# A change to a kernel

A Trainium2 kernel in Tile. Each change is traced through the code before it is run; then its result is given, and at the end why.

## The inputs

From the reference program:

~~~python
D_MODEL = 1024
BATCH = 1
SEQ = 256
DEPTH = 2
HEAD_DIM = 64
A_HEADS = 8
A_KV = 2
B_HEADS = 8
B_KV = 2
C_HEADS = 16
D_FF = 2816
GRID_W = 64
Q_BLOCK = 128
WINDOW = 128
NA_KH = 8
NA_KW = 16
ROPE_THETA = 10000.0
EPS = 1e-6
EVEN_IN = (A_HEADS + 2 * A_KV + B_HEADS + 2 * B_KV) * HEAD_DIM
EVEN_OUT = (A_HEADS + B_HEADS) * HEAD_DIM
ODD_IN = 3 * C_HEADS * HEAD_DIM
ODD_OUT = C_HEADS * HEAD_DIM
NEG_INF = -1e30
kernel_name = "hybrid_axial_window_neighbourhood_encoder"
_drawn_inputs = setup_inputs
def setup_inputs(seed: int = 0) -> dict:
    key = jax.random.key(seed)
    ks = iter(jax.random.split(key, 32))
    f32 = jnp.float32
    n_even = (DEPTH + 1) // 2
    n_odd = DEPTH // 2
    def w(shape, fan_in):
        return jax.random.normal(next(ks), shape, f32) * (fan_in ** -0.5)
    def gain(shape):
        return 1.0 + 0.1 * jax.random.normal(next(ks), shape, f32)
    return {
        "x": jax.random.normal(next(ks), (BATCH, SEQ, D_MODEL), f32),
        "ffn1_norm": gain((DEPTH, D_MODEL)),
        "ffn1_w_gate": w((DEPTH, D_MODEL, D_FF), D_MODEL),
        "ffn1_w_up": w((DEPTH, D_MODEL, D_FF), D_MODEL),
        "ffn1_w_down": w((DEPTH, D_FF, D_MODEL), D_FF),
        "mix_norm": gain((DEPTH, D_MODEL)),
        "ffn2_norm": gain((DEPTH, D_MODEL)),
        "ffn2_w_gate": w((DEPTH, D_MODEL, D_FF), D_MODEL),
        "ffn2_w_up": w((DEPTH, D_MODEL, D_FF), D_MODEL),
        "ffn2_w_down": w((DEPTH, D_FF, D_MODEL), D_FF),
        "even_w_in": w((n_even, D_MODEL, EVEN_IN), D_MODEL),
        "a_q_norm": gain((n_even, HEAD_DIM)),
        "a_k_norm": gain((n_even, HEAD_DIM)),
        "b_sink": 0.5 * jax.random.normal(next(ks), (n_even, B_HEADS), f32),
        "even_w_out": w((n_even, EVEN_OUT, D_MODEL), EVEN_OUT),
        "odd_w_qkv": w((n_odd, D_MODEL, ODD_IN), D_MODEL),
        "c_rel_bias": 0.1 * jax.random.normal(next(ks), (n_odd, C_HEADS, 2 * NA_KH - 1, 2 * NA_KW - 1), f32),
        "odd_w_out": w((n_odd, ODD_OUT, D_MODEL), ODD_OUT),
        "final_norm": gain((D_MODEL,)),
    }
def setup_inputs(seed=0):
    import zlib
    import numpy as np
    out = dict(_drawn_inputs(seed))
    spreads = {}
    factors = {'a_q_norm': 7.02, 'a_k_norm': 7.752, 'b_sink': 42.889, 'c_rel_bias': 3.317}
    for name, (base, spread) in spreads.items():
        noise = np.random.default_rng([zlib.crc32(name.encode()), seed]).standard_normal(out[name].shape)
        drawn = base * np.exp(spread * noise) if base else spread * noise
        out[name] = __import__('jax').numpy.asarray(drawn.astype(out[name].dtype))
    for name, factor in factors.items():
        out[name] = (out[name] * factor).astype(out[name].dtype)
    return out
~~~

## The kernel

This version passes the check below. Parts that the changes do not touch are left out, as marked.

~~~python
from contextlib import ExitStack
from functools import partial
import numpy as np
import concourse.bass as bass
import concourse.tile as tile
from concourse import mybir
F32 = mybir.dt.float32
F32R = mybir.dt.float32r
BF16 = mybir.dt.bfloat16
AF = mybir.ActivationFunctionType
ALU = mybir.AluOpType
AX = mybir.AxisListType
PSUM = bass.MemoryType.PSUM
P = 128
T = 256
NT = 2
D = 1024
KD = D // P
FF = 2816
HD = 64
GRID_W = 64
ROWS = T // GRID_W
EPS = 1e-6
THETA = 10000.0
NEG = -1e30
SCALE = HD ** -0.5
FF_CHUNKS = [512, 512, 512, 512, 384, 384]
DOWN = {
    0: "p0 s1 p2 s3 p4 s5 p6 s7 p8 p9 p10",
    2: "p0 s1 p2 s3 p5 p4 s7 p10 s8 p6 p9",
    3: "p0 s1 p2 s3 s5 p4 p7 p10 s8 p6 p9",
    5: "p0 s1 p2 s3 s5 p4 s7 s8 p10 p6 p9",
}
FIT = {"wp": 7, "sum": 3}
RAWS = 3
RATE = {0: 0.58, 2: 0.58, 3: 0.53, 5: 0.63}
DOWN_RATE = {0: 1.22, 2: 1.2, 3: 1.2, 5: 1.2}
ENDS = {0: [0.42, 0], 2: [0.3, 1], 3: [0.35, 0], 5: [0.4, 0]}
EVEN_RATE = [0.38, 0.48, 0.48, 0.48, 0.5]
ODD_RATE = [0.51, 0.41, 0.51, 0.49, 0.51, 0.39, 0.49, 0.51]
HELD = 2
X_WAIT = 5
R_WAIT = 7
GLU_WAIT = 5
NAT_WAIT = 2
ROPE_WAIT = [3, 3]
KB_WAIT = {
    "a": [6, 6],
    "b": [5, 7],
}
KA_WAITS = [[2, 5], [0, 5]]
QA_WAIT = [9, 9]
ROWS, ROWS_WAIT = 4, 30
BIAS_WAIT, BIAS_GAP = 4, [0, 3]
EVEN_GAP = {
    "a": [2, 2, 2, 2, 2, 2, 2, 2],
    "b": [2, 2, 2, 2, 2, 2, 3, 2],
}
ODD_GAP = [[7, 4, 4, 4, 4, 4, 4, 4], [3, 3, 5, 3, 3, 3, 5, 4]]
EVEN_WAITS = {
    "a": [[2, 3, 4, 0], [0, 3, 3, 1, 1, 1], [2, 3, 4, 0], [0, 3, 3, 1, 1, 0], [2, 3, 4, 0], [0, 3, 3, 1, 0, 0], [1, 3, 3, 0], [1, 3, 3, 1, 3, 0]],
    "b": [[1, 3, 3, 0], [0, 3, 2, 0, 0, 2], [1, 3, 2, 0], [0, 3, 0, 0, 3, 2], [2, 3, 2, 2], [0, 3, 2, 0, 0, 1], [0, 3, 2, 0], [0, 2, 2, 0, 0, 1]],
}
ODD_WAITS = [
    [[2, 4, 5, 4], [4, 5, 5, 3, 1, 2], [2, 4, 5, 4], [2, 5, 5, 5, 1, 2], [2, 4, 5, 4], [2, 6, 3, 3, 1, 2], [2, 4, 7, 4], [2, 4, 6, 3, 0, 2]],
    [[0, 2, 4, 4], [4, 3, 3, 5, 0, 3], [0, 4, 4, 4], [4, 3, 3, 6, 0, 2], [0, 4, 4, 6], [4, 2, 3, 5, 0, 2], [0, 4, 4, 4], [4, 2, 1, 5, 0, 0]],
]
WARM = 4
FILL = 2
SQ_WAIT = [10, 13]
AHEAD_START = 8
FIRST = [1, 1, 2, 2, 2]
FILLER = 128
HALF = [slice(0, HD), slice(HD, P)]
ROW = 224
BANKS = {"pj": 2, "s": 3, "o": 1, "tp": 2}
ORDERED = {
    mybir.EngineType.PE, mybir.EngineType.Activation, mybir.EngineType.DVE, mybir.EngineType.SP, mybir.EngineType.Pool
}
class Split:
    def __init__(self, raw, uses, first=False, narrow=False, kind="wp", then=None):
        self.raw, self.first, self.narrow, self.kind, self.then = raw, first, narrow, kind, then
        n = raw.shape[1]
        self.left = sum(uses[i % len(uses)] for i in range(n))
        self.parts, self.made = None, 0
    def step(self):
        return 1 if self.narrow else self.raw.shape[1]
class Piece:
    def __init__(self, split, i):
        self.split, self.i, self.w = split, i, split.raw.shape[-1]
def constants():
    f = np.float32
    def angles(pos, dim):
        inv = f(THETA) ** (-np.arange(0, dim, 2, dtype=f) / f(dim))
        a = pos.astype(f)[:, None] * inv[None, :]
        return np.cos(a), np.sin(a)
    pos = np.arange(T)
    c1, s1 = angles(pos, HD)
    cr, sr = angles(pos // GRID_W, HD // 2)
    cc, sc = angles(pos % GRID_W, HD // 2)
    ax_c = np.concatenate([cr, cr, cc, cc], 1)
    ax_s = np.concatenate([-sr, sr, -sc, sc], 1)
    ro_c = np.concatenate([c1, c1], 1)
    ro_s = np.concatenate([-s1, s1], 1)
    tab = np.stack([ax_c, ax_s, ro_c, ro_s, ro_c * f(SCALE), ro_s * f(SCALE)], 1)
    tab = tab.reshape(NT, P, 6, HD).transpose(1, 0, 2, 3).reshape(P, NT * 6 * HD)
    ident = np.eye(P, dtype=f)
    q = np.arange(P)[:, None]
    k = np.arange(P)[None, :]
    far0 = np.where(k <= q, f(0), f(NEG))
    far1 = np.where(k >= q, f(0), f(NEG))
    col = np.arange(GRID_W)
    start = np.clip(col - 8, 0, GRID_W - 16)
    inside = (col[None, :] >= start[:, None]) & (col[None, :] < start[:, None] + 16)
    near = np.where(inside, f(0), f(NEG))
    near = np.concatenate([near, near], 0)[:, ::-1]
    mats = np.concatenate([ident, near], 1)
    far = np.concatenate([far0, far1], 1)
    return {
        "c_tab": np.ascontiguousarray(tab.astype(f)),
        "c_mats": np.ascontiguousarray(mats.astype(f)),
        "c_far": np.ascontiguousarray(far.astype(f)),
    }
def pairs(stage):
    return [({"p": "plain", "s": "strassen"}[o[0]], int(o[1:])) for o in DOWN[stage].split()]
class Stage:
    def __init__(self, n):
        self.n, self.hT, self.r = n, [[], []], [None, None]
class Trunk:
    def __init__(self, ctx, tc, a, out):
        self.ctx, self.tc, self.nc, self.a, self.out = ctx, tc, tc.nc, a, out
        pool = lambda name, bufs, **kw: ctx.enter_context(tc.tile_pool(name=name, bufs=bufs, **kw))
        self.one = pool("one", 1)
        self.ph = None
        self.raw = pool("raw", RAWS)
        self.wp = pool("wp", FIT["wp"])
        self.two = pool("two", 2)
        self.acc = pool("acc", 1, space=PSUM)
        self.n = 0
        self.rate = RATE[0]
        self.tasks, self.last, self.last_v, self.late = [], [], [EPS] * NT, []
        self.units, self.whole, self.queue, self.due, self.half = self.plan(), [], [], 0, None
        self.live = {kind: 0 for kind in FIT}
    def name(self, s):
        self.n += 1
        return f"{s}_{self.n}"
    def bank(self, tag):
        return self.acc.tile([P, 512], F32, tag=tag, name=self.name(tag), bufs=BANKS[tag])
    def t(self, shape, tag, bufs=1, dtype=F32):
        return self.ph.tile(shape, dtype, tag=tag, name=self.name(tag), bufs=bufs)
    def little(self, shape, tag, bufs=1):
        return self.two.tile(shape, F32, tag=tag, name=self.name(tag), bufs=bufs)
    def phase(self, body, *args):
        with self.tc.tile_pool(name=self.name("phase"), bufs=1, reuse_waits="tile") as self.ph:
            body(*args)
    def spawn(self, gen, wait=0):
        task = [wait, gen]
        self.tasks.append(task)
        return task
    def start(self, gen):
        task = self.spawn(gen)
        self.step(task)
        return task
    def step(self, task):
        try:
            task[0] = next(task[1])
        except StopIteration:
            self.tasks.remove(task)
            task[1] = None
    def finish(self, task):
        while task[1] is not None:
            self.tick(False)
    def tick(self, supply=True):
        self.low()
        for task in list(self.tasks):
            task[0] -= 1
            if task[0] <= 0 and task[1] is not None:
                self.step(task)
        if supply:
            self.due += self.rate
            n = self.whole[0].step() if self.whole else 1
            if self.due >= n and self.room():
                self.due = min(self.due - n, n)
                self.supply()
    def room(self):
        if not self.whole:
            return False
        split = self.whole[0]
        return split.made > 0 or self.live[split.kind] < FIT[split.kind]
    def plan(self):
        a = self.a
        def columns(w2d, spans, units=None, kind="narrow"):
            w = sum(n for _, n in spans)
            k = 0
            for nk in units or (4, 4):
                pieces, o = [], 0
                for c0, n in spans:
                    src = w2d[k * P : (k + nk) * P, c0 : c0 + n].rearrange("(k p) n -> p k n", p=P)
                    pieces.append(((slice(0, P), slice(0, nk), slice(o, o + n)), src))
                    o += n
                yield pieces, nk, w, [2], kind
                k += nk
        def ffn(n, l, stage):
            c0 = 0
            for w in FF_CHUNKS:
                first = stage == 0 and c0 == 0
                yield from columns(a[n + "_w_gate"][l], [(c0, w)], FIRST if first else None, "narrow" if first else "wide")
                yield from columns(a[n + "_w_up"][l], [(c0, w)], None, "wide")
                c0 += w
            for i, (kind, pair) in enumerate(pairs(stage)):
                src = a[n + "_w_down"][l][2 * pair * P : 2 * (pair + 1) * P, :].rearrange("(k p) n -> p k n", p=P)
                uses = [2, 3 if stage == 5 and i >= len(pairs(stage)) - HELD else 2]
                yield [(slice(0, P), src)], 2, D, uses, "wide" if kind == "plain" else kind
        def even():
            w_in, w_out = a["even_w_in"][0], a["even_w_out"][0]
            for spans in ([(512, 256), (1280, 256)], [(768, 512)], [(0, 512)]):
                yield from columns(w_in, spans)
            for g in (1, 0):
                for nh in range(2):
                    pieces = []
                    for s in range(2):
                        r0 = g * 512 + s * 256
                        src = w_out[r0 : r0 + 256, nh * 512 : nh * 512 + 512].rearrange("(j p) n -> p j n", p=HD)
                        pieces.append((slice(64 * s, 64 * s + 64), src))
                    yield pieces, 4, 512, [2], "narrow"
        def odd():
            w_qkv, w_out = a["odd_w_qkv"][0], a["odd_w_out"][0]
            for g in range(2):
                for i in (1, 0, 2):
                    yield from columns(w_qkv, [(i * D + g * 512, 512)])
            for g in range(2):
                for nh in range(2):
                    src = w_out[g * 512 : g * 512 + 512, nh * 512 : nh * 512 + 512].rearrange("(j p) n -> p j n", p=P)
                    yield [(slice(0, P), src)], 4, 512, [2], "narrow"
# ... lines 235 to 240 left out
    def load(self):
# ... lines 242 to 245 left out
        if nk * w > 512:
            raw = self.raw.tile([P, nk, w], F32, tag="raw", name=self.name("raw"))
# ... lines 248 to 252 left out
        if kind == "strassen":
            self.coming(self.strassen(raw, halves))
        else:
            views = [halves(raw[:, k, :]) for k in range(nk)] if w == D else [raw[:, k : min(k + 2, nk), :] for k in range(0, nk, 2)]
            self.coming([Split(view, uses, n == 0, kind == "narrow") for n, view in enumerate(views)])
    def coming(self, splits):
        self.whole += splits
        self.queue += [Piece(split, i) for split in splits for i in range(split.raw.shape[1])]
    def strassen(self, raw, halves):
        add = lambda o, x, y: self.nc.vector.tensor_tensor(o, x, y, op=ALU.add)
        first, second = halves(raw[:, 0, :]), halves(raw[:, 1, :])
        b21, b22, b11, b12 = (t[:, i, :] for t in (first, second) for i in range(2))
        two = self.t([P, 2, 512], "two")
        flat = raw.rearrange("p k n -> p (k n)")
        def all_sums():
            add(two, second[:, 1:2, :].to_broadcast([P, 2, 512]), halves(flat[:, 512:1536]))
            add(b12, two[:, 1, :], b22)
            add(b11, b12, b21)
        return [
            Split(second[:, 0:1, :], [1], True, then=all_sums),
            Split(first, [1]),
            Split(two, [1], kind="sum"),
            Split(second, [1], kind="sum"),
        ]
    def supply(self):
        self.low()
        if not self.whole:
            return
        split = self.whole[0]
        _, a, w = split.raw.shape
        if split.parts is None:
            if split.first:
                self.load()
            if split.kind == "wp":
                split.parts = [self.wp.tile([P, 2, 512], F32R, tag=n, name=self.name(n)) for n in ("hi", "lo")]
            else:
                split.parts = [self.t([P, 2, 512], n, FIT["sum"], F32R) for n in ("shi", "slo")]
            split.parts = [t[:, :a, :w] for t in split.parts]
            self.live[split.kind] += 1
        sl = slice(split.made, split.made + split.step())
        self.high_part(split.parts[0][:, sl], split.raw[:, sl])
        split.made = sl.stop
        self.half = (split, sl)
        if split.made == a:
            self.whole.pop(0)
    def low(self, eng=None):
        if self.half is None:
            return
        split, sl = self.half
        self.half = None
        hi, lo = split.parts
        self.low_part(lo[:, sl], split.raw[:, sl], hi[:, sl], eng)
        if split.then is not None:
            split.then()
            split.then = None
    def take(self, n):
        while len(self.queue) < n:
            self.load()
        got, self.queue = self.queue[:n], self.queue[n:]
        return got
    def mm(self, ps, lh, piece, first, last, sl=slice(None), on=False):
        split = piece.split
        while split.made <= piece.i:
            self.supply()
        if self.half is not None and self.half[0] is split and self.half[1].stop > piece.i:
            self.low()
        (h, l), (wh, wl) = lh, (t[:, piece.i, sl] for t in split.parts)
        mm = partial(self.nc.tensor.matmul, skip_group_check=on)
        mm(ps, h, wh, start=first, stop=False)
        mm(ps, h, wl, start=False, stop=False)
        mm(ps, l, wh, start=False, stop=last)
        split.left -= 1
        self.live[split.kind] -= split.left == 0
        self.tick()
    def high_part(self, hi, src):
        self.nc.scalar.activation(hi, src, AF.Copy)
    def low_part(self, lo, src, hi, eng=None):
        (eng or self.nc.vector).tensor_tensor(lo, src, hi.bitcast(F32), op=ALU.subtract)
    def rstd(self, ss, n, width):
        nc = self.nc
        v = self.two.tile([P, 16], F32, tag="var", name=self.name("var"))
        nc.vector.tensor_scalar(v[:, :n], ss, 1.0 / width, EPS, op0=ALU.mult, op1=ALU.add)
        r = self.two.tile([P, 16], F32, tag=f"rstd{n}", name=self.name("rstd"), bufs=4)
        nc.gpsimd.tensor_tensor(r[:, :n], v[:, :n], self.mhalf[:, :n], op=ALU.pow)
        return r
    def row_rstd(self, tt, dest):
        nc = self.nc
        ss = self.two.tile([P, 2], F32, tag="ss", name=self.name("ss"))
        for i in range(2):
            sq = self.one.tile([P, 512], F32, tag="sq", name=self.name("sq"))
            nc.scalar.activation(sq, self.x[tt][:, i * 512 : i * 512 + 512], AF.Square, accum_out=ss[:, i : i + 1])
            yield 1
        s = self.two.tile([P, 1], F32, tag="s1", name=self.name("s1"))
        nc.vector.tensor_tensor(s, ss[:, 0:1], ss[:, 1:2], op=ALU.add)
        dest[tt] = self.rstd(s, 1, D)[:, 0:1]
    def part_h(self, tb, tt, i, k, j):
        hi = self.one.tile([P, P], F32R, tag=f"hT{tt}{k}h", name=self.name("th"))
        lo = self.one.tile([P, P], F32R, tag=f"hT{tt}{k}l", name=self.name("tl"))
        gain = self.gains[:, i * KD + k : i * KD + k + 1]
        self.nc.scalar.activation(hi, tb[:, j * P : j * P + P], AF.Copy, scale=gain)
        return hi, lo
    def part_l(self, tb, tt, i, k, j, hl):
        gain = self.gains[:, i * KD + k : i * KD + k + 1]
        self.nc.vector.scalar_tensor_tensor(
            hl[1], tb[:, j * P : j * P + P], gain, hl[0].bitcast(F32), op0=ALU.mult, op1=ALU.subtract
        )
    def prepare(self, tt, i, half, dest):
        nc = self.nc
        tb = self.bank("tp")
        for j in range(4):
            b = half * 4 + j
            nc.tensor.transpose(tb[:, j * P : (j + 1) * P], self.x[tt][:, b * P : (b + 1) * P], self.ident)
        yield 1
        his = [self.part_h(tb, tt, i, half * 4 + j, j) for j in range(4)]
        yield 1
        for j, hl in enumerate(his):
            self.part_l(tb, tt, i, half * 4 + j, j, hl)
        dest += his
    def ready(self, tt):
        while len(self.now.hT[tt]) < KD:
            self.tick(False)
        return self.now.hT[tt]
    def rstd_of(self, tt):
        while self.now.r[tt] is None:
            self.tick(False)
        return self.now.r[tt]
    def turned(self, src, n=4):
        tb = self.bank("tp")
        for i in range(n):
            self.nc.tensor.transpose(tb[:, i * P : (i + 1) * P], src[:, i * P : (i + 1) * P], self.ident)
        return tb
    def split_psum(self, tb, n, tag, dest):
        hi = self.t([P, n, P], f"{tag}h", 1, F32R)
        lo = self.t([P, n, P], f"{tag}l", 1, F32R)
        flat = lambda t: t.rearrange("p a b -> p (a b)")
        self.high_part(flat(hi), tb[:, : n * P])
        yield 1
        self.low_part(flat(lo), tb[:, : n * P], flat(hi))
        dest += [(hi[:, i, :], lo[:, i, :]) for i in range(n)]
    def stack_q(self, tb, tag, bufs, dest):
        X = [self.t([P, 4 * P], f"{tag}{s}", bufs, F32R) for s in range(2)]
        for s in range(2):
            self.high_part(X[s][HALF[s]], tb[HALF[s]])
        yield 1
        for s in range(2):
            self.low_part(X[s][HALF[1 - s]], tb[HALF[s]], X[s][HALF[s]])
        dest += [[X[s][:, b * P : b * P + P] for s in range(2)] for b in range(4)]
    def stack_k(self, tb, Z, X):
        for s in range(2):
            self.high_part(Z[s][HALF[s]], tb[HALF[s]])
        yield 1
        for s in range(2):
            self.nc.gpsimd.tensor_copy(X[s][HALF[1 - s]], Z[s][HALF[s]].bitcast(F32))
            self.low_part(X[s][HALF[s]], tb[HALF[s]], Z[s][HALF[s]])
    def keys_tiles(self, shape, name, bufs=1):
        Z, X = ([self.t(shape, f"{name}{kind}{s}", bufs, F32R) for s in range(2)] for kind in "zx")
        for s in range(2):
            self.nc.gpsimd.memset(Z[s][HALF[1 - s]].bitcast(F32), 0.0)
        return Z, X
    def project(self, hT, pieces, tag):
        ps = self.bank(tag)
        n = len(pieces)
        for k in range(n):
            self.mm(ps[:, : pieces[k].w], hT[k], pieces[k], k == 0, k == n - 1)
        return ps
    def add_to_x(self, tt, sl, ps, scale, last=True):
        nxt = self.next
        if nxt.n < 6:
            yield 1
        x = self.x[tt][:, sl.start : sl.start + ps.shape[-1]]
        self.nc.vector.scalar_tensor_tensor(x, ps, scale, x, op0=ALU.mult, op1=ALU.add)
        if last:
            self.after(tt, sl, nxt)
    def first_gates(self, W):
        nc, now = self.nc, self.now
        ps = [self.bank("s") for _ in range(NT)]
        turned = []
        def turn(j):
            banks = [self.bank("pj" if j % 2 else "tp") for _ in range(NT)]
            for tt in range(NT):
                for i in range(2):
                    k = 2 * j + i
                    nc.tensor.transpose(banks[tt][:, i * P : i * P + P], self.x[tt][:, k * P : k * P + P], self.ident)
            return banks
        def parts(j, banks):
            for i in range(2):
                self.supply()
                if i == 0 and j == 0:
                    now.hT = [[self.part_h(banks[tt], tt, 0, 0, 0)] for tt in range(NT)]
                self.low(nc.gpsimd if i == 1 else nc.vector)
            for i in range(2):
                k = 2 * j + i
                for tt in range(NT):
                    if k > 0:
                        now.hT[tt].append(self.part_h(banks[tt], tt, 0, k, i))
                    self.part_l(banks[tt], tt, 0, k, i, now.hT[tt][k])
        banks = turn(0)
        for _ in range(FILL):
            self.warm()
        parts(0, banks)
        self.due = -AHEAD_START * RATE[0]
        for tt in range(NT):
            self.spawn(self.row_rstd(tt, now.r), SQ_WAIT[tt])
        for k in range(KD):
            for tt in range(NT):
                self.mm(ps[tt], now.hT[tt][k], W[k], k == 0, k == KD - 1)
            if k % 2 == 0 and k + 2 < KD:
                parts(k // 2 + 1, turn(k // 2 + 1))
        return ps
    def ffn(self):
        nc = self.nc
        self.rate = RATE[self.now.n]
        gT = [{}, {}]
        down = pairs(self.now.n)
        tasks = []
        paired = {2 * pair: [] for kind, pair in down if kind == "strassen"}
        sums = {}
        def silu(tt, w, g, s):
            yield 1
            nc.scalar.activation(s[:, :w], g[:, :w], AF.Silu, scale=self.rstd_of(tt))
        def glu(tt, f0, w, u, s):
            yield 1
            m = self.t([P, 512], "glu", 2)
            nc.vector.scalar_tensor_tensor(m[:, :w], u[:, :w], self.now.r[tt], s[:, :w], op0=ALU.mult, op1=ALU.mult)
            yield GLU_WAIT
            n = w // P
            tb = self.turned(m, n)
            yield 1
            pairs = [f for f in range(f0, f0 + n) if f in paired and f + 1 < f0 + n]
            parts = []
            for f in pairs:
                yield from quarters(tt, f, tb, f - f0)
            if tt == 1 and f0 + n - 2 in pairs:
                n -= 1
            yield from self.split_psum(tb, n, f"g{tt}_{f0}_", parts)
            for j, part in enumerate(parts):
                gT[tt][f0 + j] = part
            for f in pairs if tt == 1 else []:
                yield from sums_of(f)
        def quarters(tt, f, tb, at):
            block = lambda i: tb[:, (at + i) * P : (at + i + 1) * P]
            if tt == 0:
                paired[f] = self.t([P, 4, P], "quarters")
                nc.scalar.activation(paired[f][:, 0:2, :].rearrange("p a b -> p (a b)"), tb[:, at * P : (at + 2) * P], AF.Copy)
                return
            q = paired[f]
            nc.scalar.activation(q[:, 2, :], block(0), AF.Copy)
            yield 1
            nc.vector.tensor_tensor(
                q[:, 3:1:-1, :], block(1).unsqueeze(1).to_broadcast([P, 2, P]), q[:, 1:3, :], op=ALU.subtract
            )
        def sums_of(f):
            k = paired[f]
            nc.vector.tensor_tensor(k[:, 1, :], k[:, 2, :], k[:, 1, :], op=ALU.subtract)
            nc.vector.tensor_tensor(k[:, 0, :], k[:, 1, :], k[:, 0, :], op=ALU.add)
            yield 1
            hi, lo = (self.t([P, 4, P], f"k{f}{p}", 1, F32R) for p in "hl")
            self.high_part(hi, k)
            yield 1
            self.low_part(lo, k, hi)
            sums[f] = [(hi[:, i, :], lo[:, i, :]) for i in (3, 2, 1, 0)]
        f0 = 0
        for ci, w in enumerate(FF_CHUNKS):
            G = self.take(KD)
            S = []
            if self.now.n + ci == 0:
                both = self.first_gates(G)
            for tt in range(NT):
                g = both[tt] if self.now.n + ci == 0 else self.project(self.ready(tt), G, "s")
                S.append(self.t([P, 512], "silu", 2))
                self.start(silu(tt, w, g, S[tt]))
            U = self.take(KD)
            for tt in range(NT):
                u = self.project(self.now.hT[tt], U, "pj")
                tasks.append(self.start(glu(tt, f0, w, u, S[tt])))
            f0 += w // P
        W = {}
        parts = [[slice(0, 512), slice(512, 1024)] for _ in range(NT)]
        if self.next.n == 6:
            self.last_gain = self.t([P, D], "last_gain")
            self.nc.sync.dma_start(self.last_gain, self.a["final_norm"].partition_broadcast(P))
            parts[1] = [slice(0, 512), slice(512, 896), slice(896, 1024)]
        Y = [[self.bank(("o", "pj")[i] if tt == 0 else "s") for i in range(2)] for tt in range(NT)]
        begun = set()
        def use(f, tt, sl, last=False, to=None):
            while f not in gT[tt]:
                self.tick(False)
            i = sl.start // 512
            at = slice(sl.start % 512, (sl.stop - 1) % 512 + 1)
            if to is not None:
                self.mm(to, gT[tt][f], W[f][i], f == held[0], last, at)
                return
            self.mm(Y[tt][i][:, at], gT[tt][f], W[f][i], (tt, i) not in begun, last, at)
            begun.add((tt, i))
        M = {}
        def seven(pair, first, last):
            b11, b21, b22, t7, t5, t8, t6 = self.take(7)
            if first:
                for task in tasks:
                    self.finish(task)
                self.rate = DOWN_RATE[self.now.n]
            f = 2 * pair
            while f not in sums:
                self.tick(False)
            def temp(name, tag, lh, piece):
                if first:
                    M[name] = self.bank(tag)
                self.mm(M[name], lh, piece, first, last)
# ... lines 561 to 568 left out
        def combine():
            op = nc.vector.scalar_tensor_tensor
            x = lambda tt, i: self.x[tt][:, i * 512 : i * 512 + 512]
            more = lambda o, y: nc.vector.tensor_tensor(o, o, y, op=ALU.add)
            yield 1
            c = self.t([P, 512], "silu", 2)
            nc.scalar.activation(c, M["1"], AF.Copy, scale=0.5)
            op(x(0, 0), M["1"], 0.5, x(0, 0), op0=ALU.mult, op1=ALU.add)
            yield 1
            v = self.t([P, 512], "silu", 2)
            op(v, M["6"], 0.5, c, op0=ALU.mult, op1=ALU.add)
            yield 1
            w = self.t([P, 512], "glu", 2)
            op(w, M["7"], -0.5, v, op0=ALU.mult, op1=ALU.add)
            yield 1
            y = self.t([P, 512], "silu", 2)
            op(y, M["5"], 0.5, v, op0=ALU.mult, op1=ALU.subtract)
            yield 1
            more(x(0, 1), y)
            z = self.t([P, 512], "glu", 2)
            yield 1
            op(z, M["5"], 0.5, w, op0=ALU.mult, op1=ALU.subtract)
            yield 1
            more(x(1, 0), w)
# ... lines 593 to 595 left out
        for i, (kind, pair) in enumerate(down[:-HELD]):
            if kind == "strassen":
                seven(pair, i == order[0], i == order[-1])
                if i == order[-1]:
                    self.start(combine())
                    self.rate, self.due = ENDS[self.now.n]
                continue
            for f in (2 * pair, 2 * pair + 1):
# ... lines 604 to 610 left out
        held = [f for _, pair in down[-HELD:] for f in (2 * pair, 2 * pair + 1)]
        for f in held:
            W[f] = self.take(2)
        for tt in range(NT):
# ... lines 615 to 619 left out
    def attend(self, qT, has_q, kT, v, has_v, tag, dest, gap, waits, norm, sink=None, bias=None, scale=None):
        nc = self.nc
        pT, sums, exs = {}, {}, {}
        def pair(tt, b0, s):
# ... lines 624 to 628 left out
            S = self.scores(tt, b0, s, qT(tt), kT, sink is not None)
            yield next(wait)
            src, m, by = self.maxima(S, tt, b0, s, sink, bias, scale)
            if e is not None:
                nc.gpsimd.tensor_tensor(e[:, s, :], sink[:, s * 4 + b0 : s * 4 + b0 + 2], m, op=ALU.add)
            yield next(wait)
            p = self.exps(src, m, by, sums[tt, b0][:, s, :])
# ... lines 636 to 647 left out
            O = self.bank("o")[:, : 2 * P]
# ... lines 649 to 651 left out
            yield next(wait)
            yield from self.split_psum(O, 2, f"{tag}{tt}{b0}", dest[tt])
        for tt in range(NT):
            for b0 in (0, 2):
                for s in range(2):
# ... lines 657 to 659 left out
                    yield gap[tt * 4 + b0 + s]
        while len(dest[NT - 1]) < 4:
            yield 1
    def weigh(self, O, b0, v, *pT):
        for i in range(2):
            for kc in range(2):
                for s in range(2):
                    self.nc.tensor.matmul(
                        O[64 * s : 64 * s + 64, i * P : i * P + P],
                        v(b0 + i, s, kc),
                        pT[s][:, i, kc, :],
                        start=(kc == 0),
                        stop=(kc == 1),
                    )
    def scores(self, tt, b0, s, qT, kT, masked):
        nc = self.nc
        S = self.bank("s").rearrange("p (h k) -> p h k", h=2)
        for i in range(2):
            q, (kz, kx) = qT[b0 + i][s], kT(b0 + i)
            nc.tensor.matmul(S[:, i, :], q, kz[s], start=True, stop=False)
            nc.tensor.matmul(S[:, i, :], q, kx[s], start=False, stop=not masked)
            if masked:
                far = 1 - tt
                nc.tensor.matmul(S[:, i, far * P : far * P + P], self.ident16, self.far[tt], start=False, stop=True)
        return S
    def maxima(self, S, tt, b0, s, sink, bias, scale):
        nc = self.nc
        m = self.little([P, 2], "m", 6)
        src, by = S, [1.0, 1.0]
        if bias is None:
            nc.vector.tensor_reduce(m, S, axis=AX.X, op=ALU.max, negate=True)
        else:
            grid = lambda t: t.rearrange("p (m k) -> p m k", k=GRID_W)
            src = self.t([P, 2, T], "p", 4)
            for i in range(2):
                nc.vector.tensor_tensor_reduce(
                    grid(src[:, i, :]), grid(S[:, i, :]), bias(tt, b0 + i, s), 1.0, NEG, ALU.add, ALU.max, m[:, i : i + 1]
                )
            mm = m
            m = self.little([P, 2], "m2", 6)
            nc.vector.tensor_scalar(m, mm, -1.0, None, op0=ALU.mult)
        if scale is not None:
            by = scale(tt, b0, s)
            mm = m
            m = self.little([P, 2], "m2", 6)
            nc.vector.tensor_tensor(m, mm, by, op=ALU.mult)
            by = [by[:, i : i + 1] for i in range(2)]
        if sink is not None:
            sk = sink[:, s * 4 + b0 : s * 4 + b0 + 2]
            mm = m
            m = self.little([P, 2], "m2", 6)
            nc.vector.scalar_tensor_tensor(m, sk, -1.0, mm, op0=ALU.mult, op1=ALU.min)
        return src, m, by
    def exps(self, src, m, by, sums):
        nc = self.nc
        p = self.t([P, 2, T], "p", 4) if src.space == PSUM else src
        for i in range(2):
            nc.scalar.activation(
                p[:, i, :], src[:, i, :], AF.Exp, bias=m[:, i : i + 1], scale=by[i], accum_out=sums[:, i : i + 1]
            )
        return p
    def normalise(self, p, sums, e, eng):
        nc = self.nc
        if e is not None:
            tot = self.little([P, 2], "tot", 6)
            nc.vector.tensor_tensor(tot, sums, e, op=ALU.add)
            sums = tot
        r = self.little([P, 2], "r", 6)
        nc.vector.reciprocal(r, sums)
        for i in range(2):
            eng.tensor_scalar(p[:, i, :], p[:, i, :], r[:, i : i + 1], 1.0, op0=ALU.mult, op1=ALU.mult)
    def transposed(self, p):
        nc = self.nc
        tb = self.bank("tp")
        for i in range(2):
            for kc in range(2):
                o = (i * 2 + kc) * P
                nc.tensor.transpose(tb[:, o : o + P], p[:, i, kc * P : kc * P + P], self.ident)
        return tb
    def rope(self, eng, dst, x, heads, axial, C, S, r=None):
# ... lines 740 to 742 left out
        def times(o, i, t):
            if r is None:
                eng.tensor_tensor(o, i, t, op=ALU.mult)
            else:
                eng.scalar_tensor_tensor(o, i, r, t, op0=ALU.mult, op1=ALU.mult)
        times(t1, x, b(C))
        for ax in range(axial):
# ... lines 750 to 754 left out
        if heads == 8:
            view = lambda t: t.rearrange("p (s j) d -> p s j d", s=2)
            for s in range(2):
                eng.tensor_tensor(dst[:, :, s, :], view(t1)[:, s], view(t2)[:, s], op=ALU.add)
        else:
            eng.tensor_tensor(dst, t1, t2, op=ALU.add)
    def squares(self, x, n, r):
        sq = self.t([P, n, HD], f"sq{n}", 2)
        flat = lambda t: t.rearrange("p a b -> p (a b)")
        self.nc.scalar.activation(flat(sq), flat(x), AF.Square, scale=r)
        return sq
    def head_rstd(self, sq, n):
        ss = self.little([P, n], f"ssq{n}", 2)
        self.nc.vector.tensor_reduce(ss, sq, axis=AX.X, op=ALU.add)
        return self.rstd(ss, n, HD)[:, :n]
    def even(self, sink):
# ... lines 771 to 782 left out
        by = [None, None]
        made = {"a": [], "b": []}
        def keys(g, tt, ps):
            yield 1
# ... lines 787 to 792 left out
            if g == "a":
                sq = self.squares(k, 2, 1.0)
                yield KA_WAITS[tt][0]
                n = self.head_rstd(sq, 2)
                nc.gpsimd.tensor_tensor(k, k, n.unsqueeze(2).to_broadcast([P, 2, HD]), op=ALU.mult)
                yield KA_WAITS[tt][1]
            self.rope(nc.gpsimd, kr, k, 2, axial[g], *tab[g][tt][2:])
            yield KB_WAIT[g][tt]
            tb = self.bank("tp")
# ... lines 802 to 805 left out
        def queries(g, tt, ps):
            yield 1
            r = self.now.r[tt]
            x = ps.rearrange("p (a b) -> p a b", a=8)
            qr = self.t([P, 4, 2, HD], "qr", 2)
            if g == "a":
                sq = self.squares(x, 8, r)
                self.rope(nc.vector, qr, x, 8, axial[g], *tab[g][tt][:2])
                yield QA_WAIT[tt]
                n = self.head_rstd(sq, 8)
                by[tt] = self.little([P, 8], f"by{tt}")
                nc.gpsimd.tensor_scalar(by[tt], n, r, 1.0, op0=ALU.mult, op1=ALU.mult)
            else:
                self.rope(nc.vector, qr, x, 8, axial[g], *tab[g][tt][:2], r)
                yield ROPE_WAIT[tt]
            tb = self.turned(qr.rearrange("p j s d -> p (j s d)"))
            yield 1
            yield from self.stack_q(tb, f"qT{g}{tt}", 1, qT[g][tt])
        def heads(g):
            return self.attend(
                lambda tt: qT[g][tt],
                lambda tt, b0: len(made[g]) > 2 + tt and all(task[1] is None for task in made[g][: 3 + tt]),
                lambda b: kT[g],
                lambda b, s, kc: vv[g][kc][:, s * HD : s * HD + HD],
# ... lines 830 to 833 left out
                EVEN_WAITS[g],
                nc.gpsimd,
                sink=sink if g == "b" else None,
                scale=(lambda tt, b, s: by[tt][:, s * 4 + b : s * 4 + b + 2]) if g == "a" else None,
            )
        def both():
            yield from heads("b")
            yield from heads("a")
        self.rate = next(rates)
        W = self.take(KD)
        for tt in range(NT):
            ps = self.project(self.ready(tt), W, "s")
            for g in "ba":
                made[g].append(self.start(keys(g, tt, ps)))
        attention = None
        for g in "ba":
            self.rate = next(rates)
            W = self.take(KD)
            for tt in range(NT):
                ps = self.project(self.now.hT[tt], W, "pj")
                made[g].append(self.start(queries(g, tt, ps)))
                if attention is None:
                    attention = self.start(both())
        self.out_proj([oT["b"], oT["a"]], attention, rates)
    def out_proj(self, oT, attention, rates):
        for g in range(2):
            self.rate = next(rates)
            W = self.take(8)
# ... lines 862 to 873 left out
    def fetch_row(self, rel, n):
        row = self.little([P, 2, ROW], "rows", ROWS)
        for j in range(2):
            off = 2 * n * 465 + (5 - j) * 31 - 48
            src = bass.AP(rel.tensor, rel.offset + off, [[1, 64], [465, 2], [1, 5 * 31 + 64]])
            self.nc.sync.dma_start(row[64 * j : 64 * j + 64, :, 0 : 5 * 31 + 64], src)
        self.rows.append(row)
    def first_rows(self, rel):
        for n in range(ROWS):
            yield ROWS_WAIT
            self.fetch_row(rel, n)
    def bias_tables(self, rel, tables, read):
        nc = self.nc
        yield BIAS_WAIT
        for n in range(8):
# ... lines 889 to 891 left out
            for i in range(2):
                row = self.rows[n][:, i, :]
                runs = bass.AP(row.tensor, row.offset, [row.ap[0], [31, 6], [1, GRID_W]])
                near = self.near.unsqueeze(1).to_broadcast([P, 6, GRID_W])
                nc.gpsimd.tensor_tensor(bias[:, i], runs, near, op=ALU.add)
                if i == 0:
                    yield BIAS_GAP[n // 4]
# ... lines 899 to 902 left out
    def odd(self, rel):
        nc = self.nc
        rates = iter(ODD_RATE)
        oT, made, groups = [[[], []], [[], []]], [[], []], []
        rs = [None, None]
        tables, read = [], [0] * 8
        self.start(self.bias_tables(rel, tables, read))
        def bias(g, tt, b, s):
            read[4 * g + b] += 1
            return tables[4 * g + b][:, s, 2 - 2 * tt : 6 - 2 * tt, ::-1]
        def natural(i, tt, ps, dst):
            yield 1
            r = self.rstd_of(tt)
            if i == 0 and rs[tt] is None:
                rs[tt] = self.little([P, 1], f"rs{tt}")
                nc.vector.tensor_scalar(rs[tt], r, SCALE, None, op0=ALU.mult)
            nat = self.t([P, 512], "nat", 2)
            nc.scalar.activation(nat, ps, AF.Copy, scale=rs[tt] if i == 0 else r)
# ... lines 921 to 929 left out
        def values(tt, ps, vv):
            yield 1
            v = self.t([P, 512], f"ov{tt}", 2)
            nc.scalar.activation(v, ps, AF.Copy, scale=self.now.r[tt])
            vv.append(v)
        def heads(g, qT, kT, vv):
            return self.attend(
                lambda tt: qT[tt],
                lambda tt, b0: (
                    len(made[g]) > 2 + tt
                    and all(task[1] is None for task in made[g][: 3 + tt])
                    and len(tables) > 4 * g + b0 + 1
                ),
# ... lines 943 to 948 left out
                ODD_WAITS[g],
                nc.vector,
                bias=lambda *at: bias(g, *at),
            )
        def both():
            yield from groups[0]
            while len(groups) == 1:
                yield 1
            yield from groups[1]
        for g in range(2):
# ... lines 959 to 961 left out
            for i in (1, 0, 2):
                self.rate = next(rates)
                W = self.take(KD)
                for tt in range(NT):
# ... lines 966 to 969 left out
                    dst = qT[tt] if i == 0 else kT
                    made[g].append(self.start(natural(i, tt, ps, dst)))
                if i == 0:
                    groups.append(heads(g, qT, kT, vv))
# ... lines 974 to 976 left out
    def after(self, tt, sl, nxt):
        nc = self.nc
        if nxt.n < 6:
            half = sl.start // 512
            self.spawn(self.prepare(tt, nxt.n, half, nxt.hT[tt]), X_WAIT)
            if half == 1:
                self.spawn(self.row_rstd(tt, nxt.r), R_WAIT)
            return
        x, w, done = self.x[tt][:, sl], sl.stop - sl.start, sl.stop == D
        sq = self.t([P, 512], "sq")
        v = self.two.tile([P, 1], F32, tag="last_v", name=self.name("v"), bufs=4)
        if tt == 1 and sl.start == 0:
            nc.scalar.activation(sq, x, AF.Square, scale=D ** -0.5, accum_out=v)
            self.last_v[tt] = v
        else:
            if tt == 1 and not done:
                nc.vector.tensor_scalar(self.last_v[tt], self.last_v[tt], EPS, None, op0=ALU.add)
            nc.vector.tensor_tensor_reduce(sq[:, :w], x, x, 1.0 / D, self.last_v[tt], ALU.mult, ALU.add, v)
            self.last_v[tt] = v
        if done:
            r = self.two.tile([P, 1], F32, tag="last_r", name=self.name("r"))
            nc.gpsimd.tensor_tensor(r, v, self.mhalf[:, 0:1], op=ALU.pow)
        if sl.start and not done:
            self.late.append(sl)
            return
        if not done:
            nc.gpsimd.tensor_tensor(self.last[tt][:, sl], x, self.last_gain[:, sl], op=ALU.mult)
            return
        for part in (*self.late, sl):
            y = self.last[tt][:, part]
            nc.vector.tensor_tensor(y, self.x[tt][:, part], self.last_gain[:, part], op=ALU.mult)
        self.late = []
        out = self.out.rearrange("b s d -> (b s) d")[tt * P : tt * P + P, :]
        own, other = slice(0, 704), slice(704, D)
        nc.scalar.activation(self.last[tt][:, other], self.last[tt][:, other], AF.Copy, scale=r)
        nc.vector.tensor_scalar(self.last[tt][:, own], self.last[tt][:, own], r, None, op0=ALU.mult)
        for queue, part in ((nc.sync, own), (nc.scalar, other)):
            queue.dma_start(out[:, part], self.last[tt][:, part])
    def next_stage(self):
        self.now, self.next = self.next, Stage(self.next.n + 1)
    def tables(self):
        nc = self.nc
        yield 30
        self.tab = self.even_pool.tile([P, NT, 6, HD], F32, tag="tab", name="tab")
        nc.sync.dma_start(self.tab, self.a["c_tab"].rearrange("p (t i d) -> p t i d", t=NT, i=6))
        m16 = self.even_pool.tile([P, 4 * P], BF16, tag="m16", name="m16")
        nc.gpsimd.tensor_copy(m16[:, 0:P], self.ident)
        far = self.even_pool.tile([P, 2 * P], F32, tag="far", name="far")
        nc.sync.dma_start(far, self.a["c_far"])
        nc.gpsimd.tensor_copy(m16[:, P : 3 * P], far)
        self.ident16 = m16[:, 0:P]
        self.far = [m16[:, P : 2 * P], m16[:, 2 * P : 3 * P]]
        self.sink = self.little([P, 8], "sink")
        nc.sync.dma_start(self.sink, self.a["b_sink"][0].partition_broadcast(P))
        gq = self.even_pool.tile([P, 2, HD], F32, tag="gq", name="gq")
        nc.sync.dma_start(gq[:, 0, :], self.a["a_q_norm"][0].partition_broadcast(P))
        nc.sync.dma_start(gq[:, 1, :], self.a["a_k_norm"][0].partition_broadcast(P))
        self.gtab = self.even_pool.tile([P, NT, 4, HD], F32, tag="gtab", name="gtab")
        nc.gpsimd.tensor_scalar(gq[:, 0, :], gq[:, 0, :], SCALE, 1.0, op0=ALU.mult, op1=ALU.mult)
        for tt in range(NT):
            for i in range(2):
                nc.gpsimd.tensor_tensor(self.gtab[:, tt, 2 * i, :], self.tab[:, tt, 0, :], gq[:, i, :], op=ALU.mult)
                for o in range(0, HD, 16):
                    n = o + 16 if o % 32 == 0 else o - 16
                    nc.gpsimd.tensor_tensor(
                        self.gtab[:, tt, 2 * i + 1, o : o + 16],
                        self.tab[:, tt, 1, o : o + 16],
                        gq[:, i, n : n + 16],
                        op=ALU.mult,
                    )
    def run(self):
        nc, a, one = self.nc, self.a, self.one
        zeros = one.tile([P, 512], F32, tag="sq", name="zeros")
        nc.vector.memset(zeros, 0.0)
        zero16 = zeros.bitcast(BF16)[:, 0:512]
        self.warm = lambda: nc.tensor.matmul(self.bank("o"), zero16[:, :P], zero16, start=True, stop=True)
        for _ in range(WARM):
            self.warm()
        self.mhalf = self.little([P, FILLER], "mhalf")
        nc.gpsimd.memset(self.mhalf, -0.5)
        mats = self.mats = one.tile([P, 2 * P], F32, tag="mats", name="mats")
        self.ident = mats[:, 0:P]
        self.near = mats[:, P : P + GRID_W]
        self.gains = mats[:, P + GRID_W : P + GRID_W + 6 * KD]
        self.x = [one.tile([P, D], F32, tag=f"x{tt}", name=f"x{tt}") for tt in range(NT)]
        xin = a["x"].rearrange("b s d -> (b s) d")
        def load_x(queue, c0, c1):
            for tt in range(NT):
                queue.dma_start(self.x[tt][:, c0:c1], xin[tt * P : tt * P + P, c0:c1])
# ... lines 1066 to 1080 left out
        with self.tc.tile_pool(name="tables", bufs=1, reuse_waits="tile") as self.even_pool:
# ... lines 1082 to 1094 left out
_INS = [
# ... lines 1096 to 1099 left out
def kernel(**inputs):
# ... lines 1101 to 1109 left out
    for n, v in {**given, **fixed}.items():
        arrays[f"in_{n}"] = v
        args[n] = nc.dram_tensor(f"in_{n}", v.shape, mybir.dt.from_np(v.dtype), kind="ExternalInput").ap()
    out = nc.dram_tensor("out_0", (1, T, D), F32, kind="ExternalOutput").ap()
    with tile.TileContext(nc, schedule_with_timeline_sim=True) as tc, ExitStack() as ctx:
        ctx.enter_context(tc.manual_schedule(engines=ORDERED))
        Trunk(ctx, tc, args, out).run()
# ... lines 1117 to 1119 left out
~~~

## The check

Each version is built for the chip and then run in the instruction-level simulator with its race detector on. The run must end, and the outputs must be finite and agree with the reference within bounds. A version can fail by a data race, a semaphore race, a deadlock, NaN or inf, wrong values, a read of memory that it has not written, or a refusal by the build. The simulator fills memory that was never written with NaN and refuses most reads of bytes that still belong to an earlier tile. Tile gives a tile its slot at its first write; tiles of one tag take their slots in the order in which the code first writes them, while other ready work may be reordered; a deadlock over slots is found when the kernel is built.

## Change 1, to the kernel above

~~~diff
--- before.py
+++ after.py
@@ -67,8 +67,9 @@
 ]
 WARM = 4
 FILL = 2
-SQ_WAIT = [10, 13]
-AHEAD_START = 8
+SQ_WAIT = [5, 8]
+SQ_GAP = 4
+AHEAD_START = 9
 FIRST = [1, 1, 2, 2, 2]
 FILLER = 128
 HALF = [slice(0, HD), slice(HD, P)]
@@ -345,6 +346,17 @@
         s = self.two.tile([P, 1], F32, tag="s1", name=self.name("s1"))
         nc.vector.tensor_tensor(s, ss[:, 0:1], ss[:, 1:2], op=ALU.add)
         dest[tt] = self.rstd(s, 1, D)[:, 0:1]
+    def first_rstd(self, tt, dest):
+        v = EPS
+        for i in range(2):
+            sq = self.one.tile([P, 512], F32, tag="sq", name=self.name("sq"))
+            x = self.x[tt][:, i * 512 : i * 512 + 512]
+            old, v = v, self.two.tile([P, 1], F32, tag="first_v", name=self.name("v"))
+            self.nc.vector.tensor_tensor_reduce(sq, x, x, 1.0 / D, old, ALU.mult, ALU.add, v)
+            yield SQ_GAP
+        r = self.two.tile([P, 1], F32, tag="first_r", name=self.name("r"))
+        self.nc.gpsimd.tensor_tensor(r, v, self.mhalf[:, 0:1], op=ALU.pow)
+        dest[tt] = r
     def part_h(self, tb, tt, i, k, j):
         hi = self.one.tile([P, P], F32R, tag=f"hT{tt}{k}h", name=self.name("th"))
         lo = self.one.tile([P, P], F32R, tag=f"hT{tt}{k}l", name=self.name("tl"))
@@ -436,7 +448,8 @@
             return banks
         def parts(j, banks):
             for i in range(2):
-                self.supply()
+                if W[2 * j + i].split.made <= W[2 * j + i].i:
+                    self.supply()
                 if i == 0 and j == 0:
                     now.hT = [[self.part_h(banks[tt], tt, 0, 0, 0)] for tt in range(NT)]
                 self.low(nc.gpsimd if i == 1 else nc.vector)
@@ -452,7 +465,7 @@
         parts(0, banks)
         self.due = -AHEAD_START * RATE[0]
         for tt in range(NT):
-            self.spawn(self.row_rstd(tt, now.r), SQ_WAIT[tt])
+            self.spawn(self.first_rstd(tt, now.r), SQ_WAIT[tt])
         for k in range(KD):
             for tt in range(NT):
                 self.mm(ps[tt], now.hT[tt][k], W[k], k == 0, k == KD - 1)
~~~

### Trace

1. Hunks in order.
   - Constants: `SQ_WAIT` goes from [10, 13] to [5, 8], `SQ_GAP = 4` is new, and `AHEAD_START` goes from 8 to 9.
   - New generator `first_rstd`: it uses tag "sq" in pool `one` (1 buffer), tags "first_v" and "first_r" in pool `two`, VectorE `tensor_tensor_reduce` and a GpSimd `pow`.
   - `parts`: `self.supply()` is now conditional on `W[2 * j + i].split.made <= W[2 * j + i].i`.
   - The spawn in `first_gates` now starts `first_rstd` in place of `row_rstd`.

2. `AHEAD_START`. `self.due = -AHEAD_START * RATE[0]` gives -9 * 0.58 = -5.22. Each tick with supply adds 0.58. With narrow splits n = 1, so the tick supply resumes when due reaches 1, after 11 ticks (6.38 - 5.22 = 1.16). Question: can a piece be missing until then? In `mm`, `while split.made <= piece.i: self.supply()` makes any piece before its matmul. This affects pacing only.

3. The conditional supply. `FIRST = [1, 1, 2, 2, 2]` sums to 8 pieces, matching KD = 8, and each is a `Piece` with `.split` and `.i`, where `split.made` starts at 0.
   - First trip, j = 0: piece 0 has made 0 <= 0, so it is supplied and `low` runs on VectorE. Piece 1 is supplied likewise and `low` runs on GpSimd.
   - Middle trip, j = 1: W[2] and W[3] share one split (nk = 2, narrow, step 1). W[2] has i = 0 and made 0, so it is supplied. W[3] has i = 1 and made 1, so it is supplied.
   - Last trip, j = 3: `parts` runs after k = 4, that is after 10 matmuls. Due is then 0.58, so the tick has not supplied yet.
   - If a piece were already made, would its low part be lost? `self.low` finishes whatever `self.half` holds, or returns when it is None, and `mm` also calls `low` when the half covers the piece.

   Nothing reads an unmade part here. The number of live wp tiles can only be equal or lower than before at this place.

4. Arithmetic and operands of `first_rstd`. The first trip has old = EPS (a float) and writes v = EPS + sum(x^2)/1024 over columns 0:512. The second trip has old = the first v as a [P, 1] scalar and adds columns 512:1024. The seed as a float or a tile has the same form as in `after`, where `self.last_v[tt]` begins as EPS. Operands are SBUF fp32 starting at partition 0: x, sq, old, v. That also keeps both SBUF inputs in one quadrant. GpSimd raises v to `self.mhalf[:, 0:1]` = -0.5, with all operands in SBUF, so PSUM is not touched. `mhalf` is memset in `run` ahead of this. The value is the wanted reciprocal root.

5. Tag "sq". It has one slot, first held by `zeros`, which the warm matmuls read. `for _ in range(FILL): self.warm()` comes before the spawns, so in the printed order those reads precede the first sq write. Each later sq is written by one VectorE instruction and never read, so each release depends only on that write. The four sq tiles follow one another. Lines 1066 to 1080 are left out; the printed lines show no cycle here.

6. Tag "first_r". There are two requests on two slots (`self.two = pool("two", 2)`), one for each tt. Both stay live through stage 0 as `now.r`. No third request exists, so this closes.

7. Tag "first_v". `self.two.tile([P, 1], F32, tag="first_v", name=self.name("v"))` passes no bufs, so the tag gets the pool's 2 slots. There are two generators with two tiles each, so four tiles. Whether two slots suffice depends on the interleaving, so the ticks are counted. `tick` subtracts 1 and steps at <= 0; each `mm` in `first_gates` ticks once, and 8 * 2 = 16 ticks occur.
   - tt = 0, wait 5: steps on tick 5. It writes v0a and yields 4.
   - tt = 1, wait 8: steps on tick 8. It writes v1a and yields 4.
   - tt = 0: steps on tick 9. It reads v0a and writes v0b.
   - tt = 1: steps on tick 12. It reads v1a and writes v1b.
   - tt = 0: tick 13, `pow` reads v0b.
   - tt = 1: tick 16, `pow` reads v1b.

   First-write order is therefore v0a, v1a, v0b, v1b, all on VectorE.

8. Slots by hand. v0a takes slot 0 on tick 5. v1a takes slot 1 on tick 8. On tick 9 the instruction `self.nc.vector.tensor_tensor_reduce(sq, x, x, 1.0 / D, old, ALU.mult, ALU.add, v)` has old = v0a and v = v0b, so v0b needs a slot at this very write.
   - Slot 0 is freed when all accessors of v0a are finished, and this instruction is itself an accessor of v0a. It would have to finish before it may start.
   - Slot 1 is freed when v1a's last accessor is finished, which is the tick-12 instruction writing v1b. That one is later on VectorE, and v1b's first write follows v0b's within the tag.

   Neither slot can come free.

9. Could another order rescue it? If v0b were written before v1a, two slots would do: v0a and v0b, then v1a in slot 0, and v1b once the `pow` had read v0b. The waits prevent that: 8 comes before 5 + 4 = 9. The tag's first writes also follow the code's order, and `ctx.enter_context(tc.manual_schedule(engines=ORDERED))` includes VectorE. Could a nested `tick` shift the count? In `first_gates` no `rstd_of` or `ready` is called, and the silu tasks that call `rstd_of` start only after it returns. The order stands.

10. Comparison inside the same code. `after` builds a similar chain with `tag="last_v"`, but there `bufs=4` is given, so an old and a new value for both tiles fit. The removed `row_rstd` had no such chain: its `ss` is one tile for each tt, filled in two column writes, and its two tiles fit the two slots. The new generator alone needs three simultaneous "first_v" tiles.

11. Space growth is a few small [P, 1] tiles, and smaller `SQ_WAIT` values read x columns loaded by DMAs that Tile tracks. Neither adds an earlier fault.

12. Weighing: the conditional supply, the operand rules, the arithmetic and the sq reuse close. The "first_v" rotation does not: the second reduce for tt = 0 needs a slot that only its own completion, or a later VectorE instruction, can free. This cycle is present on every schedule that the code order allows, and it is met while slots are assigned at build, before any value exists. The forecast is a deadlock over slots.

Verdict before the run: it deadlocks (chance of passing: 4 in 100).

### Result

The version deadlocked.

~~~text
DeadlockException: Deadlock detected!
Tile raw_35_164 (needed by I-165, InstDMACopy from kernel.py::252) is waiting for a slot of tag 'raw' of pool 'raw' (bufs=3); all of that tag's slots are held by raw_12_110, raw_19_124, raw_26_136.
Tile v_64_246 (needed by I-247, InstCustomDveAnt from kernel.py::355) is waiting for a slot of tag 'first_v' of pool 'two' (bufs=2); all of that tag's slots are held by v_47_198, v_62_240.
If the tiles on a line above must be live at the same time, raise bufs= for their tag or give some of them another tag.
  line 1127, in kernel: with tile.TileContext(nc, schedule_with_timeline_sim=True) as tc, ExitStack() as ctx:
~~~

## Trying a fix

Step 8 found it: `v_64_246` is v0b, and `v_47_198` and `v_62_240` are v0a and v1a, filling `first_v` (bufs=2). The `raw_35_164` line likely follows from stalled VectorE work. A repair must supply further slots; four cover the whole chain, as for `last_v`.

~~~diff
--- before.py
+++ after.py
@@ -352,5 +352,5 @@
             sq = self.one.tile([P, 512], F32, tag="sq", name=self.name("sq"))
             x = self.x[tt][:, i * 512 : i * 512 + 512]
-            old, v = v, self.two.tile([P, 1], F32, tag="first_v", name=self.name("v"))
+            old, v = v, self.two.tile([P, 1], F32, tag="first_v", name=self.name("v"), bufs=4)
             self.nc.vector.tensor_tensor_reduce(sq, x, x, 1.0 / D, old, ALU.mult, ALU.add, v)
             yield SQ_GAP
~~~

Only four `first_v` tiles are ever requested, so with four slots no write waits for another tile's release. The earlier waits and the conditional supply stay. The new risk is SBUF space: two more one-column slots in pool `two`, whose total rests partly on left-out lines. The `raw` wait could also have a cause of its own, but its three holders need VectorE reads that the stalled reduce blocks, so that is less likely. Chance of passing: 90 in 100.

The patched version passed the check.

The run confirms that four slots let the build finish, and that the raw wait needed no cure of its own; the patched version was not run on a chip. That the three raw holders need blocked VectorE reads rests partly on the left-out lines of `load`. The patch cures the fault for the check. It gives up two small slots of space, no overlap and no part of the change; `last_v` already has four. "A repair must supply further slots" was too strong: by step 9 two slots do if v0b is written before v1a, which a later start for tt = 1 would bring. Four is also one more than this order needs, since v1b can take the slot of v0a.

## Why change 1 failed

Three rules of Tile decide the case: a tile gets its slot at its first write and the tiles of one tag are first written in code order, as the check states, and a slot returns only after all accessors of its tile, which is how Tile releases tiles. Before the change `row_rstd` ran here: its `ss` is one tile for each tt, filled by two column writes, so no write of a new tile read an old one of its tag.

On a chip. The build stops while the instructions are being ordered, so no program exists and nothing reaches a chip.

The trace in hindsight. The forecast before the first run was right. Steps 7 and 8 decided it, and their tick counts hold. Three tiles are live in code order on tick 9 and again on tick 12; only the wait on tick 9 closes on itself, since on tick 12 v0b is still to be read only by the `pow` on GpSimd, which does not need v1b.

Step 10 is false in "The removed `row_rstd`": the method stays and `after` still spawns it; only its spawn in `first_gates` was replaced. For the same reason step 5 is too wide in "Each later sq is written by one VectorE instruction": in later stages `row_rstd` still writes "sq" tiles from ScalarE.

Step 2 is false in "after 11 ticks": `parts(3)` has made the last narrow pieces by tick 10, so the head of `whole` is then likely a wide split with n = 2, and due first reaches 2 on tick 13 (-5.22 + 7.54 = 2.32). Step 3 is false in "after 10 matmuls": ten `mm` calls have run, each of three matmuls. None of these slips touches the "first_v" count.

Step 5 rested partly on left-out lines. The patched version retains the single "sq" slot and the conditional `supply`, so neither is a fault under this check. The trace did not foresee the raw line of the message.

To carry over. When an instruction reads an old tile while writing a new one under the same tag, write out the tag's first writes in order, across all generators that use it, and count the tiles live at each against the tag's `bufs`, including the tile that the writing instruction itself reads. Where the count is above `bufs`, the build deadlocks if no slot can come free without that write or one ordered after it.
